# A change to a kernel

A Trainium2 kernel in Tile. Each change is traced through the code before it is run; then its result is given, and at the end why.

## The inputs

From the reference program:

~~~python
D_MODEL = 1024
BATCH = 1
SEQ = 1024
DEPTH = 1
GRID_W = 64
CTX_LEN = 256
A_HEAD_DIM = 64
A_HEADS = D_MODEL // A_HEAD_DIM
A_WIDTH = A_HEADS * A_HEAD_DIM
A_DECAY_LORA = 64
A_ICLR_LORA = 64
A_CONV = 3
R_QK_DIM = 256
R_HEADS = D_MODEL // R_QK_DIM
R_V_DIM = 2 * R_QK_DIM
R_QK_WIDTH = R_HEADS * R_QK_DIM
R_V_WIDTH = R_HEADS * R_V_DIM
R_CHUNK = 128
ROPE_BASE = 10000.0
NORM_EPS = 1e-6
A_GN_EPS = 64e-5
R_GN_EPS = 1e-5
L2_EPS = 1e-12
IN_SIZES = (3 * A_WIDTH, A_WIDTH, 2 * A_DECAY_LORA, 2 * A_ICLR_LORA,
            R_QK_WIDTH, R_QK_WIDTH, R_V_WIDTH, R_V_WIDTH, D_MODEL, D_MODEL)
N_IN = sum(IN_SIZES)
kernel_name = 'hybrid_rwkv7_retention_prefix_block'
_first_inputs = setup_inputs
_narrow_inputs = setup_inputs
~~~

The reference program's inputs, by name, type and shape:

~~~text
x: float32 [1, 1024, 1024]
c: float32 [1, 1024]
ctx: float32 [1, 256, 1024]
c_ctx: float32 [1024]
norm_w: float32 [1, 1024]
ada_w: float32 [1, 1024, 3072]
ada_b: float32 [1, 3072]
w_in: float32 [1, 1024, 12544]
a_conv: float32 [1, 3, 3072]
a_w_up: float32 [1, 2, 64, 1024]
a_w0: float32 [1, 2, 1024]
a_a_up: float32 [1, 2, 64, 1024]
a_a0: float32 [1, 2, 1024]
a_k_k: float32 [1, 1024]
a_k_a: float32 [1, 1024]
a_r_k: float32 [1, 16, 64]
a_ln_w: float32 [1, 1024]
a_ln_b: float32 [1, 1024]
a_w_out: float32 [1, 1024, 1024]
r_decay: float32 [1, 2, 4]
r_ln_w: float32 [1, 2048]
r_ln_b: float32 [1, 2048]
r_w_out: float32 [1, 2048, 1024]
w_out: float32 [1, 1024, 1024]
final_norm_w: float32 [1024]
~~~

## The kernel

This version passes the check below. Parts that the changes do not touch are left out, as marked.

~~~python
import math
from contextlib import ExitStack
import numpy as np
import concourse.bass as bass
from concourse import mybir
F32 = mybir.dt.float32
F32R = mybir.dt.float32r
AF = mybir.ActivationFunctionType
ALU = mybir.AluOpType
PSUM = bass.MemoryType.PSUM
DRAM = bass.MemoryType.DRAM
P = 128
D = 1024
KT = 8
CTX = 256
LAT = 1024
T = CTX + LAT
NPAIR = 8
C = 64
NU = T // C
NCU = CTX // C
RH = 4
NORM_EPS = 1e-6
A_GN_EPS = 64e-5
R_GN_EPS = 1e-5
L2_EPS = 1e-12
# ... lines 27 to 32 stand in the diff
URGENT = 3000
PV_C, PV_CC, PV_NW, PV_AB, PV_CV, PV_W0, PV_A0 = 0, 8, 16, 24, 48, 120, 136
PV_KK, PV_KA, PV_RK, PV_LW, PV_LB, PV_RLW, PV_RLB = 152, 160, 168, 176, 184, 192, 208
NPV = 224
BLOCKS = ((0, 256), (256, 512), (768, 512))
LBLOCKS = BLOCKS[1:]
def constants():
    f = np.float32
    ident = np.eye(P, dtype=f)
    ones_bd = np.kron(np.eye(2), np.ones((64, 64))).astype(f)
    s = np.arange(64)
    strict = (s[:, None] < s[None, :]).astype(f)
    incl = (s[:, None] <= s[None, :]).astype(f)
    mask = np.concatenate([np.concatenate([0.5 * incl, incl], 0), np.concatenate([incl, 0.5 * incl], 0),
                           np.concatenate([strict, strict], 0),
                           np.repeat([0.5, 1.0], 64)[:, None], np.repeat([1.0, 0.5], 64)[:, None]], 1).astype(f)
    eye32 = np.broadcast_to(np.eye(32, dtype=f).reshape(1, 1024), (P, 1024))
    freqs = 10000.0 ** (-np.arange(64, dtype=np.float64) / 64)
    fr = np.concatenate([freqs, freqs])
    sg = np.concatenate([np.ones(64), -np.ones(64)])
    rope = np.concatenate([
        np.cos(fr[:, None] * np.arange(16)), np.sin(fr[:, None] * np.arange(16)) * sg[:, None],
        np.cos(fr[:, None] * np.arange(64)), np.sin(fr[:, None] * np.arange(64)) * sg[:, None]], 1)
    rope = np.concatenate([rope, rope / 16.0], 1).astype(f)
    j = np.arange(P)[:, None]
    i = np.arange(P)[None, :]
    dist = np.concatenate([np.maximum(i - j, 0), np.maximum(j - i, 0), i >= j, j >= i], 1)
    iot = np.broadcast_to(np.concatenate([np.arange(P) + 1, P - np.arange(P)]), (P, 2 * P))
    kdec = np.stack([P - 1 - np.arange(P), np.arange(P)], 1)
    return {
        "k_ident": ident, "k_ones": ones_bd, "k_mask": mask,
        "k_eye32": eye32,
        "k_rope": rope, "k_dist": dist, "k_iota": iot, "k_kdec": kdec,
    }
def layout(inp):
    g = {k: np.asarray(v) for k, v in inp.items()}
    cols = [g["c"][0], g["c_ctx"], g["norm_w"][0], g["ada_b"][0], g["a_conv"][0], g["a_w0"][0],
            g["a_a0"][0], g["a_k_k"][0], g["a_k_a"][0], g["a_r_k"][0], g["a_ln_w"][0],
            g["a_ln_b"][0], g["r_ln_w"][0], g["r_ln_b"][0]]
    pv = np.concatenate([np.reshape(x, (-1, P)) for x in cols], 0).T
    def tiles(w):
        k, n = w.shape
        return w.reshape(k // P, P, n // P, P).transpose(2, 1, 0, 3)
    o = {
        "x": np.concatenate([g["ctx"][0], g["x"][0]], 0),
        "pv": pv,
# ... lines 79 to 83 left out
        "wa": tiles(g["a_w_out"][0]),
# ... lines 85 to 90 left out
    return {k: np.ascontiguousarray(v.astype(np.float32, copy=False)) for k, v in o.items()}
class Kern:
    def __init__(self, nc, tc, ins, out):
        self.nc, self.tc, self.ins, self.out = nc, tc, ins, out
# ... lines 95 to 97 left out
    def nm(self, s):
        self.n += 1
        return f"{s}_{self.n}"
    def run(self, upto=9):
        nc, tc, ins = self.nc, self.tc, self.ins
        with ExitStack() as ctx:
            cp = ctx.enter_context(tc.tile_pool(name="const", bufs=1))
            dp = ctx.enter_context(tc.tile_pool(name="scratch", bufs=1, space=DRAM))
            self.cp, self.dp = cp, dp
            def const(name, shape, src):
                t = cp.tile(shape, F32, name=name)
                nc.sync.dma_start(t, src)
                return t
            self.pv = const("pv", [P, NPV], ins["pv"])
            self.ident = const("ident", [P, P], ins["k_ident"])
            self.ones = const("ones", [P, P], ins["k_ones"])
            self.mask = const("mask", [P, 3 * C + 2], ins["k_mask"])
            self.ph = cp.tile([P, NPV], F32, name="ph")
            nc.gpsimd.tensor_scalar(self.ph, self.pv, 0.5, None, op0=ALU.mult)
            self.pc = cp.tile([P, NPAIR, 2, NU], F32, name="pc")
            self.eps = cp.tile([P, 4], F32, name="eps")
            for i, e in enumerate((NORM_EPS, A_GN_EPS, R_GN_EPS, L2_EPS)):
                nc.gpsimd.memset(self.eps[:, i:i + 1], e)
            dr = lambda name, shape: dp.tile(shape, F32, name=name)
            self.kcD = dr("kcD", [NPAIR, 2, P, CTX])
# ... lines 123 to 129 left out
            self.qD = dr("qD", [RH, P, 2, LAT])
            self.kD = dr("kD", [RH, P, 2, T])
            self.vD = dr("vD", [RH, T, 512])
# ... lines 133 to 135 left out
            self.orD = dr("orD", [16, P, LAT])
            with ExitStack() as c1:
                up = c1.enter_context(tc.tile_pool(name="u", bufs=1))
                self.uh = [up.tile([P, T], F32R, name=f"uh{k}") for k in range(KT)]
                self.ul = [up.tile([P, T], F32R, name=f"ul{k}") for k in range(KT)]
                with tc.tile_pool(name="w1a", bufs=2) as wp:
                    self.phase0()
                    if upto >= 1:
                        self.phase1a(wp)
# ... lines 145 to 150 left out
    def split(self, hi, lo, src, eng=None):
        nc = self.nc
        nc.scalar.copy(hi, src)
        (eng or nc.vector).tensor_tensor(lo, src, hi.bitcast(F32), op=ALU.subtract)
    def phase0(self):
        nc, tc, ins, pv = self.nc, self.tc, self.ins, self.pv
        with tc.tile_pool(name="p0", bufs=1) as p0, tc.tile_pool(name="p0x", bufs=3) as px, \
                tc.tile_pool(name="p0ps", bufs=2, space=PSUM) as pt, \
                tc.tile_pool(name="p0pa", bufs=1, space=PSUM) as pa:
# ... lines 160 to 163 left out
            nc.scalar.activation(sgm, pv[:, 0:16], AF.Tanh, scale=0.5)
            nc.vector.tensor_scalar(sgm, sgm, 1.0, None, op0=ALU.add)
# ... lines 166 to 169 left out
            for t in range(10):
                xt = px.tile([P, D], F32, tag="x", name=f"x{t}", bufs=10)
                nc.sync.dma_start(xt, ins["x"][t * P:(t + 1) * P, :])
                xs.append(xt)
            pr = pa.tile([P, 512], F32, name="ada_ps")
            for k in range(KT):
                aw = px.tile([P, 2 * D], F32, tag="aw", name=f"aw{k}", bufs=2)
                nc.sync.dma_start(aw, ins["ada_w"][k, :, 0:2 * D])
# ... lines 178 to 184 left out
            for t in range(10):
                nc.vector.tensor_scalar(xs[t], xs[t], ss[:, t:t + 1], None, op0=ALU.mult)
                for hh in range(2):
                    tp = pt.tile([P, 4, P], F32, tag="tp", name=f"tp{t}{hh}")
                    for k in range(4):
                        nc.tensor.transpose(tp[:, k, :], xs[t][:, (4 * hh + k) * P:(4 * hh + k + 1) * P], self.ident)
                    (nc.scalar.copy if hh else nc.vector.tensor_copy)(xnt[:, 4 * hh:4 * hh + 4, t * P:(t + 1) * P], tp)
            adr = px.tile([2, 4, 512], F32, tag="aw", name="adr", bufs=2)
            for q in range(4):
                nc.scalar.copy(adr[:, q, :], pr[32 * q:32 * q + 2, :])
            mp = pa.tile([P, 16, 2], F32, name="mod_ps")
            for q in range(4):
                for j in range(4):
                    nc.tensor.transpose(mp[:, 4 * q + j, :], adr[:, q, P * j:P * j + P], self.ident[0:2, 0:2])
            mod = p0.tile([P, 16, 2], F32, name="mod")
            ab = pv[:, PV_AB:PV_AB + 16].rearrange("p (k o) -> p k o", o=1).broadcast_to([P, 16, 2])
            nc.vector.tensor_tensor(mod, mp, ab, op=ALU.add)
            amul = p0.tile([P, 8, 2], F32, name="amul")
            nw = pv[:, PV_NW:PV_NW + 8].rearrange("p (k o) -> p k o", o=1).broadcast_to([P, 8, 2])
            nc.vector.tensor_scalar(amul, mod[:, 8:16, :], 1.0, None, op0=ALU.add)
            nc.vector.tensor_tensor(amul, amul, nw, op=ALU.mult)
            for k in range(KT):
                x, hi = xnt[:, k], self.uh[k]
                eng = nc.gpsimd if k % 2 else nc.vector
                for cc, a, b in ((1, 0, CTX), (0, CTX, T)):
                    scale, shift = amul[:, k, cc:cc + 1], mod[:, k, cc:cc + 1]
                    nc.scalar.activation(hi[:, a:b], x[:, a:b], AF.Identity, scale=scale, bias=shift)
                    eng.tensor_scalar(x[:, a:b], x[:, a:b], scale, shift, op0=ALU.mult, op1=ALU.add)
                nc.vector.tensor_tensor(self.ul[k], x, hi.bitcast(F32), op=ALU.subtract)
    def load_w(self, ct, pool):
        nc = self.nc
        raw = pool.tile([P, KT, P], F32, tag="wraw", name=f"wr{ct}", bufs=1)
        nc.sync.dma_start(raw, self.ins["w_in"][ct])
        hi = pool.tile([P, KT, P], F32R, tag="whi", name=f"wh{ct}", bufs=2)
        lo = pool.tile([P, KT, P], F32R, tag="wlo", name=f"wl{ct}", bufs=2)
        self.split(hi, lo, raw)
        return hi, lo
    def gemm(self, ct, blocks, pool, ps, evac):
        nc = self.nc
        hi, lo = self.load_w(ct, pool)
        for (t0, n) in blocks:
            acc = ps.tile([P, 512], F32, tag="gm", name=self.nm("gm"))
            for k in range(KT):
                nc.tensor.matmul(acc[:, :n], hi[:, k, :], self.uh[k][:, t0:t0 + n], start=(k == 0), stop=False)
                nc.tensor.matmul(acc[:, :n], hi[:, k, :], self.ul[k][:, t0:t0 + n], start=False, stop=False)
                nc.tensor.matmul(acc[:, :n], lo[:, k, :], self.uh[k][:, t0:t0 + n], start=False, stop=(k == KT - 1))
            evac(t0, n, acc[:, :n])
    def phase1a(self, wp):
        nc, tc, ins, pv = self.nc, self.tc, self.ins, self.pv
        with ExitStack() as c:
            l1 = c.enter_context(tc.tile_pool(name="lora", bufs=1, reuse_waits="tile"))
            self.sa = c.enter_context(tc.tile_pool(name="sta", bufs=1, reuse_waits="tile"))
            gps = c.enter_context(tc.tile_pool(name="gps1", bufs=4, space=PSUM, reuse_waits="tile"))
            self.aps = c.enter_context(tc.tile_pool(name="aps", bufs=3, space=PSUM, reuse_waits="tile"))
            self.tps = c.enter_context(tc.tile_pool(name="tps", bufs=1, space=PSUM, reuse_waits="tile"))
# ... lines 240 to 243 left out
            nc.sync.dma_start(self.rope, ins["k_rope"])
            self.l1 = l1
            self.lx = [[l1.tile([P, T], F32R, name=f"lx{w}{d}") for d in range(2)] for w in range(2)]
            for w, fn in ((0, AF.Tanh), (1, AF.Copy)):
                full = self.slot("lf")
                self.gemm(32 + w, BLOCKS, wp, gps, lambda t0, n, a: nc.scalar.activation(full[:, t0:t0 + n], a, fn))
                hi, lo = self.slot("lh", F32R)[:, :T], self.slot("ll", F32R)[:, :T]
                self.split(hi, lo, full[:, :T])
                for d in range(2):
                    rows = slice(64 * d, 64 * d + 64)
                    nc.gpsimd.tensor_copy(self.lx[w][d][0:64], hi[rows])
                    nc.gpsimd.tensor_copy(self.lx[w][d][64:128], lo[rows])
            fill = []
            sp = self.sa
            for h in range(RH):
                for part in range(2):
                    fill.append(lambda h=h, part=part: self.rope_proj(
                        34 + 2 * h + part, self.qD[h][:, part, :], part, 160, False, wp, gps, sp))
# ... lines 262 to 279 left out
    def slot(self, name, dt=F32):
        t = self.sa.tile([P, NU * (C + 1)], dt, tag="s", name=self.nm(name), bufs=10)
        return t
    def conv_proj(self, ct, wi, lat_only, wp, gps, name):
        nc, pv = self.nc, self.pv
# ... lines 285 to 300 left out
    def stage_a(self, p, wp, gps, bonus):
        nc, pv = self.nc, self.pv
# ... lines 303 to 316 left out
        for (t0, n) in BLOCKS:
# ... lines 318 to 325 left out
        for d in range(2):
            src = vc
            if d == 1:
                src = self.slot("vr")
                for a, b in ((0, CTX), (CTX, T)):
                    nc.gpsimd.tensor_copy(src[:, a:b], vc[:, a:b][:, ::-1])
            vt = self.slot("vt")
            for q in range(0, 10, 4):
                m = min(4, 10 - q)
                tp = self.tps.tile([P, 512], F32, tag="t", name=self.nm("vtp"))
# ... lines 336 to 338 left out
            v4 = vt[:, :T].rearrange("q (t h c) -> q t h c", h=2, c=C)
# ... lines 340 to 365 left out
    def stage_a_dir(self, p, d, kc, kk, rc, kds):
        nc, pv = self.nc, self.pv
# ... lines 368 to 377 left out
        for (t0, n) in BLOCKS:
# ... lines 379 to 383 left out
            dst = cs3[:, u0:u0 + nu, 1:C + 1]
            if d == 1:
                dst = dst[:, ::-1, ::-1]
# ... lines 387 to 399 left out
        kd = self.slot("kd")
# ... lines 401 to 415 left out
        kx = self.slot("kx")
# ... lines 417 to 429 left out
    def mm(self, *a, **k):
        return self.pin(self.nc.tensor.matmul(*a, **k))
    def pin(self, ins):
        if self.last_pe is not None:
            self.tc.add_manual_dep(ins.ins, self.last_pe, mybir.DependencyInfo(
# ... lines 435 to 437 left out
    def phase1b(self):
        nc, tc = self.nc, self.tc
        with ExitStack() as c:
            self.rw = c.enter_context(tc.tile_pool(name="rw", bufs=1, side="right", reuse_waits="tile"))
            self.pA = c.enter_context(tc.tile_pool(name="pA", bufs=3, space=PSUM, reuse_waits="tile"))
            self.pC = c.enter_context(tc.tile_pool(name="pC", bufs=2, space=PSUM, reuse_waits="tile"))
            self.pO = c.enter_context(tc.tile_pool(name="pO", bufs=1, space=PSUM, reuse_waits="tile"))
            self.gps = c.enter_context(tc.tile_pool(name="gps2", bufs=2, space=PSUM, reuse_waits="tile"))
            self.st = c.enter_context(tc.tile_pool(name="st1b", bufs=2, reuse_waits="tile"))
            self.wp = c.enter_context(tc.tile_pool(name="w1b", bufs=1, reuse_waits="tile"))
# ... lines 448 to 475 left out
    def load_job(self, job):
        size, cols = job
        hi = self.wp.tile([P, size, KT, P], F32R, tag=f"hi{size}", name=self.nm("wh"))
        lo = self.wp.tile([P, size, KT, P], F32R, tag=f"lo{size}", name=self.nm("wl"))
        v = len(cols[0]) == 2
        for i in range(size if v else len(cols)):
            src = self.ins["w_in"][cols[0][0] + i if v else cols[i][0]]
            for k in range(0, KT, 4):
                raw = self.rw.tile([P, 4, P], F32, tag="hn", name=self.nm("wraw"), bufs=3)
# ... lines 485 to 488 left out
    def filler(self, jobs):
        nxt = self.load_job(jobs[0])
        for n, (size, cols) in enumerate(jobs):
            hi, lo = nxt
            nxt = self.load_job(jobs[n + 1]) if n + 1 < len(jobs) else None
# ... lines 494 to 498 left out
    def gate_late(self, dst, silu, hi, lo):
        nc = self.nc
        for (t0, n) in LBLOCKS:
            acc = self.gps.tile([P, 512], F32, tag="gm", name=self.nm("gm"))
# ... lines 503 to 510 left out
    def gate_out(self, acc, dst, silu, sp):
        nc = self.nc
        st = sp.tile([P, 512], F32, tag="st", name=self.nm("gp"), bufs=2 + (sp is self.sa))
        nc.scalar.activation(st, acc, AF.Tanh, scale=0.5)
# ... lines 515 to 520 left out
    def v_proj(self, dst, hi, lo):
        nc = self.nc
        for t in range(0, 10, 2):
            acc = self.gps.tile([P, 2, 256], F32, tag="gm", name=self.nm("gv"))
# ... lines 525 to 535 left out
            st = self.st.tile([P, 2, 256], F32, tag="st", name=self.nm("vst"), bufs=2)
            nc.scalar.copy(st, acc)
            nc.sync.dma_start(dst[t * P:(t + 2) * P, :].rearrange("(i q) c -> q i c", q=P), st)
    def rope_proj(self, ct, dst, part, ro, with_ctx, wp, gps, sp):
# ... lines 540 to 548 left out
        def evac(t0, n, a):
            st = sp.tile([P, 512], F32, tag="st", name=self.nm("rp"), bufs=3)[:, :n]
# ... lines 551 to 565 left out
    def ada_gate(self, cb, pg):
        nc, ins = self.nc, self.ins
# ... lines 568 to 573 left out
        acc = pg.tile([P, 512], F32, tag="ps", name="gacc", bufs=6)
# ... lines 575 to 586 left out
            b = pg.tile([P, 512], F32, tag="ps", name=f"gb{q}", bufs=6)
# ... lines 588 to 614 left out
        for _ in self.inv:
            pass
    def load_k(self, dst, p, d, u0, rows=slice(0, P)):
        if u0 < NCU:
            self.nc.sync.dma_start(dst, self.kcD[p, d, rows].rearrange("p (u j) -> p u j", j=C))
        else:
            src = self.krD[p, d, rows, 0].rearrange("p (u j) -> p u j", j=C)
# ... lines 622 to 626 left out
    def inverses(self, n, subs):
# ... lines 628 to 630 left out
        def load(sub):
            kt = rw.tile([P, 4, C], F32, tag="kt", name=self.nm("kt"), bufs=2)
# ... lines 633 to 635 left out
        nxt = load(subs[0])
        yield
        for q in range(8):
            bk, kt = nxt
            if q < 7:
                nxt = load(subs[q + 1])
            pa = self.pA.tile([P, 4, C], F32, tag="A", name=self.nm("B"))
# ... lines 643 to 645 left out
            for b in (0, 64):
                for r in (0, 32):
                    rs = slice(b + r, b + r + 32)
# ... lines 649 to 655 left out
        tl = inv("TL")
        nc.sync.dma_start(tl, self.ins["k_eye32"].rearrange("p (a b) -> p a b", b=32))
        for j in range(31):
# ... lines 659 to 661 left out
            nc.vector.tensor_tensor(t3, et[:, j + 1:, j:j + 1].broadcast_to([P, n, m]),
                                    tl[:, j:j + 1, 0:m].broadcast_to([P, n, m]), op=ALU.mult)
            nc.vector.tensor_tensor(tl[:, j + 1:, 0:m], tl[:, j + 1:, 0:m], t3, op=ALU.subtract)
            if j % 5 == 4:
                yield
        td = inv("TD")
        for i in range(0, 32, 8):
            nc.vector.transpose(td.rearrange("p u i -> p i u")[:, i:i + 8], tl[:, i:i + 8])
        tn = inv("TN")
        for i in range(0, 32, 8):
            nc.vector.transpose(tn.rearrange("p u j -> p j u")[:, i:i + 8], tl.rearrange("p i j -> p j i")[:, i:i + 8])
        yield
        for q in range(2):
            ln = slice(16 * q, 16 * q + 16)
# ... lines 676 to 682 left out
            for b in (0, 64):
                nc.scalar.mul(t[b + 32:b + 64, :, 0:32], pi[b + 32:b + 64], -1.0)
            yield
# ... lines 686 to 690 left out
            for b in (0, 64):
                nc.vector.tensor_copy(t[b:b + 32, :, 0:32], tdq[b:b + 32])
                nc.scalar.copy(t[b:b + 32, :, 32:64], pi[b:b + 32])
                nc.gpsimd.memset(t[b + 32:b + 64, :, 0:32], 0.0)
            yield
    def chunk_loads(self, p, d, u0):
# ... lines 697 to 701 left out
        if u0 >= NCU:
            src = self.krD[p, d, :, 1].rearrange("p (u j) -> p u j", j=C)
            nc.sync.dma_start(ka[:, 1], src[:, u0 - NCU:u0 - NCU + 4, :])
        return bk, ka, u0 < NCU
    def chunk_mats(self, loads):
# ... lines 707 to 709 left out
        strict = lambda va: self.mask[va, 2 * C:3 * C].rearrange("p (o c) -> p o c", o=1).broadcast_to([64, 4, C])
        if ctx:
            pk = self.pA.tile([P, 4, C], F32, tag="A", name=self.nm("A"))
            for i in range(4):
                for h, ch, va in self.HEADS:
                    self.mm(pk[va, i, :], bk[ch, i, C - C * h:2 * C - C * h], ka[ch, 2 * h, i, :], start=True, stop=True)
            for h, ch, va in self.HEADS:
                nc.vector.tensor_tensor(ka[va, 2 * h], pk[va], strict(va), op=ALU.mult)
        else:
            aa = rw.tile([P, 2, 4, C], F32, tag="aa", name=self.nm("aa"), bufs=4)
            for h, ch, va in self.HEADS:
                pa = self.pA.tile([P, 4, 2, C], F32, tag="A", name=self.nm("A"))
                for i in range(4):
                    self.mm(pa[:, i], bk[ch, i, :], ka[ch, h:h + 2, i, :], start=True, stop=True)
                m = self.mask[:, C * h:C * h + C].rearrange("p (o c) -> p o c", o=1).broadcast_to([P, 4, C])
                nc.vector.tensor_tensor(aa[:, h], pa[:, :, 1 - h], m, op=ALU.mult)
                nc.vector.tensor_tensor(ka[va, 2 * h], pa[va, :, h], strict(va), op=ALU.mult)
        pt = self.pA.tile([P, 4, 2 * C], F32, tag="A", name=self.nm("bt"))
        for i in range(4):
            self.pin(nc.tensor.transpose(pt[:, i, :], bk[:, i, :], self.ident))
        bt = rw.tile([P, 4, 2 * C], F32, tag="bt", name=self.nm("bt"), bufs=4)
        for h in range(2):
            nc.scalar.mul(bt[:, :, C * h:C * h + C], pt[:, :, C * h:C * h + C], self.mask[:, 3 * C + h:3 * C + h + 1])
        return ka, aa, bt
    def chain_step(self, chains, sv, uv, extra):
# ... lines 735 to 740 left out
        for ci, (ka, bt, t2, i) in enumerate(chains):
            for h, ch, va in self.HEADS:
                self.mm(px[ch, ci, :], ka[:, 2 * h, i, :], sv[:, h, ci, :], start=True, stop=True)
        xs = rw.tile([P, n, C], F32, tag="xs", name=self.nm("xs"), bufs=1)
        with self.tc.high_priority(offset=URGENT):
            nc.scalar.mul(xs, px, -1.0)
# ... lines 747 to 749 left out
        for ci, (ka, bt, t2, i) in enumerate(chains):
            for h, ch, va in self.HEADS:
                self.mm(pu[ch, ci, :], t2[ch], xs[ch, ci, :], start=True, stop=True)
        with self.tc.high_priority(offset=URGENT):
            for h, ch, va in self.HEADS:
                (nc.scalar.copy if h else nc.vector.tensor_copy)(uv[ch, h], pu[ch])
# ... lines 756 to 758 left out
    def chain_state(self, chains, pcs, sv, uv, new):
# ... lines 760 to 762 left out
        for h, ch, va in self.HEADS:
            nc.gpsimd.tensor_tensor(sp[ch], sv[ch, h], pcs[ch].broadcast_to([64, n, C]), op=ALU.mult)
        ps = self.pC.tile([P, n, C], F32, tag="C", name=self.nm("S"))
        for ci, (ka, bt, t2, i) in enumerate(chains):
            for h, ch, va in self.HEADS:
                self.mm(ps[ch, ci, :], bt[:, i, C * h:C * h + C], uv[:, h, ci, :], start=True, stop=True)
        with self.tc.high_priority(offset=URGENT):
            for ci in range(n):
                for h, ch, va in self.HEADS:
                    nc.vector.scalar_tensor_tensor(new(h, ci)[ch], ps[ch, ci, :], pcs[ch, ci, :], sp[ch, ci, :],
                                                   op0=ALU.mult, op1=ALU.add)
    def load_v(self, dsts, p, d, u0, n):
        for dst in dsts:
            for h, ch, va in self.HEADS:
                self.nc.sync.dma_start(dst(h)[va], self.vtD[p, d, h][:, u0:u0 + n, :])
    def step_inv(self, n=1):
        for _ in range(n):
            next(self.inv, None)
    def chain_ctx(self, pd, t2):
        nc, rw = self.nc, self.rw
        new = lambda tag: rw.tile([P, 2, 4, C], F32, tag=tag, name=self.nm(tag), bufs=2)
        p0 = pd[0][0]
        def values(s):
            vals[s] = new("sv"), new("uv")
            for t in vals[s]:
                for h, ch, va in self.HEADS:
                    src = self.vtD[p0:p0 + 2, :, h, :, s, :].rearrange("p d q c -> q p d c")
                    nc.sync.dma_start(t[va, h].rearrange("q (p d) c -> q p d c", d=2), src)
# ... lines 791 to 793 left out
        for x in pd + [None]:
            nx = self.chunk_loads(*x, 0) if x else None
            if ld:
                self.fill(2.0)
                mats.append(self.chunk_mats(ld))
# ... lines 799 to 801 left out
        for s in range(4):
# ... lines 803 to 805 left out
            chains = [(ka, bt, t2[:, 4 * ci + s, :], s) for ci, (ka, aa, bt) in enumerate(mats)]
            pcs = self.pc[:, p0:p0 + 2, :, s:s + 1].rearrange("q p d o -> q (p d) o")
            share = self.chain_step(chains, sv, uv, (self.step_inv, self.step_inv))
            if s < 3:
                dst = lambda h, ci: vals[s + 1][0][:, h, ci, :]
            else:
                end = rw.tile([P, 4, C], F32, tag="xs", name=self.nm("send"), bufs=1)
                dst = lambda h, ci: end[:, ci, :]
            self.chain_state(chains, pcs, sv, uv, dst)
# ... lines 815 to 818 left out
    def chain_lat(self, p, t2, mats):
        nc, rw = self.nc, self.rw
        oT = rw.tile([P, LAT], F32, tag="oT", name=self.nm("oT"), bufs=1)
        new = lambda tag: rw.tile([P, 2, 2, 4, C], F32, tag=tag, name=self.nm(tag), bufs=2)
        def values(b):
            r = new("sv"), new("uv")
# ... lines 825 to 830 left out
        for b in range(4):
            u0 = NCU + 4 * b
            nxt, loads = [], {}
# ... lines 834 to 838 left out
            def mat(d):
                if d in loads:
                    nxt.append(self.chunk_mats(loads[d]))
            svt, uvt = vals[b]
            po = self.pO.tile([P, 2, 4, C], F32, tag="O", name=self.nm("O"))
            for i in range(4):
                s = 4 * b + i
                sv, uv = svt[:, :, :, i, :], uvt[:, :, :, i, :]
                chains = [(ka, bt, t2[b // 2][:, 4 * (2 * (b % 2) + d) + i, :], i)
                          for d, (ka, aa, bt) in enumerate(mats)]
# ... lines 849 to 857 left out
                    pcs = self.pc[:, p, :, u0 + i:u0 + i + 1]
                    self.chain_state(chains, pcs, sv, uv, lambda h, ci: nx[:, h, ci, :])
                for d, (ka, aa, bt) in enumerate(mats):
                    for h, ch, va in self.HEADS:
                        self.mm(po[ch, d, i, :], sv[ch, h, d, :], ka[ch, 1, i, :], start=True, stop=False)
                    for h, ch, va in self.HEADS:
                        self.mm(po[ch, d, i, :], uv[:, h, d, :], aa[:, h, i, :], start=False, stop=True)
                if i < 3:
                    self.fill(share)
            f = oT[:, 256 * b:256 * b + 256]
            r = oT[:, LAT - 256 * b - 256:LAT - 256 * b][:, ::-1]
            pf = po[:, 0].rearrange("p a c -> p (a c)")
            pr = po[:, 1].rearrange("p a c -> p (a c)")
            if b < 2:
                nc.scalar.copy(f, pf)
                nc.scalar.copy(r, pr)
            else:
                nc.vector.tensor_tensor(f, pf, f, op=ALU.add)
                nc.vector.tensor_tensor(r, pr, r, op=ALU.add)
            self.fill(share)
            mats = nxt
        nc.sync.dma_start(self.oD[p], oT)
        return mats
    def phase2(self):
        nc, tc = self.nc, self.tc
# ... lines 883 to 900 stand in the diff
        raw, hi, lo = tile("raw", F32, 2), tile("hi", F32R, 3), tile("lo", F32R, 3)
        self.nc.sync.dma_start(raw, src)
        for k in range(0, kt, kt // 4):
            ks = slice(k, k + kt // 4)
# ... lines 905 to 911 stand in the diff
        return hl
    def prod(self, acc, w, a, first, last):
        hi, lo = w
        n = len(a)
        for k, x in enumerate(a):
            self.nc.tensor.matmul(acc, hi[:, k, :], x[:, 0], start=first and k == 0, stop=False)
            self.nc.tensor.matmul(acc, hi[:, k, :], x[:, 1], start=False, stop=False)
            self.nc.tensor.matmul(acc, lo[:, k, :], x[:, 0], start=False, stop=last and k == n - 1)
    def out_a(self, ps):
        nc = self.nc
        for t0 in (0, 512):
# ... lines 923 to 929 stand in the diff
                nc.sync.dma_start(self.maD[m][:, t0:t0 + 512], ma)
    def rwkv_norm(self, p, t0, ps):
# ... lines 932 to 938 stand in the diff
        nc.vector.scalar_tensor_tensor(x, pm, -1.0 / 64, x, op0=ALU.mult, op1=ALU.add)
        sq = self.wp.tile([P, 512], F32, tag="sq", name=self.nm("sq"), bufs=1)
        nc.scalar.activation(sq, x, AF.Square)
        pq = psum("va")
        nc.tensor.matmul(pq, self.ones, sq, start=True, stop=True)
        nc.scalar.activation(sq, pq, AF.Ln, bias=self.eps[:, 1:2], scale=1.0 / 64)
        nc.scalar.activation(sq, sq, AF.Exp, scale=-0.5)
        nc.vector.tensor_tensor(x, x, sq, op=ALU.mult)
        nc.vector.tensor_scalar(x, x, col(PV_LW), col(PV_LB), op0=ALU.mult, op1=ALU.add)
        for src, op in ((self.bonD, ALU.add), (self.gD, ALU.mult)):
            t = self.wp.tile([P, 512], F32, tag="ma", name=self.nm("bg"), bufs=2)
            nc.sync.dma_start(t, src[p][:, t0:t0 + 512])
            nc.gpsimd.tensor_tensor(x, x, t, op=op)
        hl = self.ap.tile([P, 2, 512], F32R, tag=f"a{p}", name=self.nm("act"), bufs=1)
        self.split(hl[:, 0], hl[:, 1], x)
        return hl
    def retention(self):
        nc, re, ins = self.nc, self.re, self.ins
        one = lambda name, shape: re.tile(shape, F32, name=name)
        rd = one("rd", [1, 8])
        nc.sync.dma_start(rd, ins["rdec"])
        lg = one("lg", [P, 8])
        lg1 = one("lg1", [P, 8])
        nc.gpsimd.partition_broadcast(lg1, rd, channels=P)
        nc.scalar.activation(lg, lg1, AF.Exp)
        nc.vector.tensor_scalar(lg, lg, -1.0, None, op0=ALU.mult)
        cd = one("cd", [P, 8])
        nc.scalar.activation(cd, lg, AF.Exp, scale=float(P))
        kdt = one("kdt", [P, 2])
        nc.sync.dma_start(kdt, ins["k_kdec"])
        dist = one("dist", [P, 4, P])
# ... lines 970 to 1090 stand in the diff
        tile = lambda shape, tag, bufs=1, dt=F32: ac.tile(shape, dt, tag=tag, name=self.nm(tag), bufs=bufs)
        psum = lambda n, name: ps.tile([P, n], F32, tag="ps", name=self.nm(name), bufs=6)
        fn = tile([P, D], "fn")
        nc.sync.dma_start(fn, ins["fnw"].broadcast_to([P, D]))
        self.gate = tile([P, D], "gate")
        for t0 in (0, 512):
            orr = early if t0 == 0 else [self.act(self.orD, k, t0, f"a{k}") for k in range(8)]
            orr += [self.act(self.orD, k, t0, f"or{k}", ac) for k in range(8, 16)]
            mg = []
            for m in range(8):
                pr = psum(512, "yr")
                for g in (0, 8):
                    self.prod(pr, self.weights(ins["wr"][m][:, g:g + 8], 8), orr[g:g + 8], g == 0, g == 8)
                ma, mb = tile([P, 512], "ma", 2), tile([P, 512], "mb", 2)
                nc.sync.dma_start(ma, self.maD[m][:, t0:t0 + 512])
                nc.sync.dma_start(mb, self.mbD[m][:, t0:t0 + 512])
                nc.vector.scalar_tensor_tensor(mb, mb, 1.0, pr, op0=ALU.add, op1=ALU.mult)
                nc.vector.tensor_tensor(ma, ma, mb, op=ALU.add)
                hl = tile([P, 2, 512], f"mg{m}", 1, F32R)
                self.split(hl[:, 0], hl[:, 1], ma)
                mg.append(hl)
            if t0 == 0:
                self.ada_gate(ac, ps)
                nc.scalar.preload_act_table_set("natural_log_exp_and_others")
            xr, ss = [], []
            for t in range(4):
                x = tile([P, D], f"x{t}")
                nc.sync.dma_start(x, ins["x"][CTX + t0 + P * t:CTX + t0 + P * t + P, :])
                xr.append(x)
                ss.append(tile([P, 6], f"ss{t}"))
            for q in range(4):
                cols = slice(256 * q, 256 * q + 256)
                w = [self.weights(ins["wo"][:, g:g + 4, cols], 4) for g in (0, 4)]
                for t in range(4):
                    acc = psum(256, "po")
                    for k in range(8):
                        ah, al = mg[k][:, 0, P * t:P * t + P], mg[k][:, 1, P * t:P * t + P]
                        hi, lo = w[k // 4][0][:, k % 4, :], w[k // 4][1][:, k % 4, :]
                        nc.tensor.matmul(acc, ah, hi, start=(k == 0), stop=False)
                        nc.tensor.matmul(acc, ah, lo, start=False, stop=False)
                        nc.tensor.matmul(acc, al, hi, start=False, stop=(k == 7))
                    tm = tile([P, 256], "tm", 2)
                    nc.vector.tensor_tensor(tm, acc, self.gate[:, cols], op=ALU.mult)
                    nc.vector.tensor_tensor(xr[t][:, cols], xr[t][:, cols], tm, op=ALU.add)
                    sq = tile([P, 256], "sq", 2)
                    nc.scalar.activation(sq, xr[t][:, cols], AF.Square, accum_out=ss[t][:, q:q + 1])
            for t in range(4):
                st = ss[t]
                nc.vector.tensor_reduce(st[:, 4:5], st[:, 0:4], axis=mybir.AxisListType.X, op=ALU.add)
                nc.scalar.activation(st[:, 5:6], st[:, 4:5], AF.Ln, bias=self.eps[:, 0:1], scale=1.0 / D)
                nc.scalar.activation(st[:, 5:6], st[:, 5:6], AF.Exp, scale=-0.5)
                for a in (0, 512):
                    o = slice(a, a + 512)
                    nc.vector.scalar_tensor_tensor(xr[t][:, o], xr[t][:, o], st[:, 5:6], fn[:, o], op0=ALU.mult, op1=ALU.mult)
                nc.sync.dma_start(self.out[t0 + P * t:t0 + P * t + P, :], xr[t])
def kernel(**inputs):
# ... lines 1147 to 1151 left out
    ins = {k[3:]: nc.dram_tensor(k, v.shape, F32, kind="ExternalInput").ap() for k, v in arrays.items()}
    out = nc.dram_tensor("out_0", (LAT, D), F32, kind="ExternalOutput").ap()
    with tile.TileContext(nc, schedule_with_timeline_sim=True) as tc:
        Kern(nc, tc, ins, out).run()
    r = run_bass_kernel_spmd(nc, [arrays], core_ids=[0])
    return np.asarray(r.results[0]["out_0"]).reshape(1, LAT, D)
~~~

## The check

Each version is built for the chip and then run in the instruction-level simulator with its race detector on. The run must end, and the outputs must be finite and agree with the reference within bounds. A version can fail by a data race, a semaphore race, a deadlock, NaN or inf, wrong values, a read of memory that it has not written, or a refusal by the build. The simulator fills memory that was never written with NaN and refuses most reads of bytes that still belong to an earlier tile. Tile gives a tile its slot at its first write; tiles of one tag take their slots in the order in which the code first writes them, while other ready work may be reordered; a deadlock over slots is found when the kernel is built.

## Change 1, to the kernel above

~~~diff
--- before.py
+++ after.py
@@ -27,6 +27,8 @@
 CDEC = math.exp(-0.5)
 EARLY = 6
 LAG = 2
+VR, VT, RS, KX, QX, SS, SH, PB, ON = 1, 11, 5, 3, 2, 6, 5, 9, 3
+WR, WH, AR = 2, 3, 1
 RES = 2
 TAIL = 0
 HEAD_FILL = 28.0
@@ -883,18 +885,28 @@
         with ExitStack() as c:
             pool = lambda name, **k: tc.tile_pool(name=name, bufs=1, reuse_waits="tile", **k)
             self.ap = c.enter_context(pool("acts"))
-            self.wp = c.enter_context(pool("wout"))
             ps = c.enter_context(pool("psA", space=PSUM))
             with ExitStack() as c2:
+                self.wp = c2.enter_context(pool("wa"))
                 self.re = c2.enter_context(pool("re"))
                 self.pR = c2.enter_context(pool("pR", space=PSUM))
                 tc.keep_in_program_order(nc.scalar.preload_act_table_set("natural_log_exp_and_others"))
                 self.retention()
                 self.out_a(ps)
                 early = [self.act(self.orD, k, 0, f"a{k}") for k in range(8)]
+            self.wp = c.enter_context(pool("wout"))
             ac = c.enter_context(pool("act3"))
             ps = c.enter_context(pool("psB", space=PSUM))
             self.phase3(early, ac, ps)
+    def weights_a(self, src):
+        out = []
+        for g in (0, 4):
+            raw, hi, lo = [self.wp.tile([P, 4, P], dt, tag=tag, name=self.nm(tag), bufs=bufs) for tag, dt, bufs in
+                           (("raw", F32, WR), ("hi", F32R, WH), ("lo", F32R, WH))]
+            self.nc.sync.dma_start(raw, src[:, g:g + 4])
+            self.split(hi, lo, raw)
+            out.append((hi, lo))
+        return out
     def weights(self, src, kt):
         n = 1024 // kt
         tile = lambda tag, dt, bufs: self.wp.tile([P, kt, n], dt, tag=tag, name=self.nm(tag), bufs=bufs)
@@ -905,7 +917,7 @@
             self.split(hi[:, ks], lo[:, ks], raw[:, ks])
         return hi, lo
     def act(self, src, k, t0, tag, pool=None):
-        raw = self.ap.tile([P, 512], F32, tag="ar", name=self.nm("ar"), bufs=2)
+        raw = self.ap.tile([P, 512], F32, tag="ar", name=self.nm("ar"), bufs=AR)
         self.nc.sync.dma_start(raw, src[k][:, t0:t0 + 512])
         hl = (pool or self.ap).tile([P, 2, 512], F32R, tag=tag, name=self.nm("act"), bufs=1)
         self.split(hl[:, 0], hl[:, 1], raw)
@@ -923,7 +935,8 @@
             oa = [self.rwkv_norm(k, t0, ps) for k in range(8)]
             for m in range(8):
                 pa = ps.tile([P, 512], F32, tag="ps", name=self.nm("ya"), bufs=2)
-                self.prod(pa, self.weights(self.ins["wa"][m], 8), oa, True, True)
+                for g, w in enumerate(self.weights_a(self.ins["wa"][m])):
+                    self.prod(pa, w, oa[4 * g:4 * g + 4], g == 0, g == 1)
                 ma = self.wp.tile([P, 512], F32, tag="ma", name=self.nm("ma"), bufs=2)
                 nc.sync.dma_start(ma, self.maD[m][:, t0:t0 + 512])
                 nc.vector.scalar_tensor_tensor(ma, ma, 1.0, pa, op0=ALU.add, op1=ALU.mult)
@@ -932,7 +945,7 @@
         nc = self.nc
         col = lambda base: self.ph[:, base + p:base + p + 1]
         psum = lambda name: ps.tile([P, 512], F32, tag="ps", name=self.nm(name), bufs=2)
-        x = self.ap.tile([P, 512], F32, tag="ar", name=self.nm("ar"), bufs=2)
+        x = self.ap.tile([P, 512], F32, tag="ar", name=self.nm("ar"), bufs=AR)
         nc.sync.dma_start(x, self.oD[p][:, t0:t0 + 512])
         pm = psum("mu")
         nc.tensor.matmul(pm, self.ones, x, start=True, stop=True)
@@ -970,121 +983,171 @@
         nc.sync.dma_start(dist.rearrange("p a b -> p (a b)"), ins["k_dist"])
         io = one("io", [P, 2, P])
         nc.sync.dma_start(io.rearrange("p a b -> p (a b)"), ins["k_iota"])
-        self.tails = []
+        self.tails, self.lg, self.cd = [], lg, cd
+        fwd = iter(())
         for h in range(RH):
-            self.ret_head(h, lg, cd, kdt, dist, io)
+            dec = self.ret_decay(h, lg, kdt, dist, io)
+            vt, pb, fw = {}, {}, []
+            for _ in self.ret_back(h, dec, vt, pb, fw):
+                next(fwd, None)
+            for _ in fwd:
+                pass
+            fwd = self.ret_fwd(h, dec, vt, pb, fw)
+        for _ in fwd:
+            pass
         for t in self.tails:
             next(t)
-    def ret_head(self, h, lg, cd, kdt, dist, io):
-        nc, re, ins, pv = self.nc, self.re, self.ins, self.pv
-        tl = lambda tag, shape, bufs: re.tile(shape, F32, tag=tag, name=self.nm(tag), bufs=bufs)
-        qd = tl("qd", [P, 2, P], 2)
-        kd = tl("kd", [P, 2], 2)
-        md = tl("md", [P, 2, P], 2)
+    def rt(self, tag, shape, bufs, dt=F32):
+        return self.re.tile(shape, dt, tag=tag, name=self.nm(tag), bufs=bufs)
+    def rpsum(self, name, shape=(P, 512)):
+        return self.pR.tile(list(shape), F32, tag="R", bufs=6, name=self.nm(name))
+    def ret_decay(self, h, lg, kdt, dist, io):
+        nc = self.nc
+        qd, kd, md = self.rt("qd", [P, 2, P], 2), self.rt("kd", [P, 2], 2), self.rt("md", [P, 2, P], 1)
         for d in range(2):
             lgd = lg[:, 4 * d + h:4 * d + h + 1]
             nc.scalar.activation(kd[:, d:d + 1], kdt[:, d:d + 1], AF.Exp, scale=lgd)
             nc.scalar.activation(qd[:, d, :], io[:, d, :], AF.Exp, scale=lgd)
             nc.scalar.activation(md[:, d, :], dist[:, d, :], AF.Exp, scale=lgd)
         nc.gpsimd.tensor_tensor(md, md, dist[:, 2:4, :], op=ALU.mult)
-        mk = tl("mk", [P, P], 2)
+        mk = self.rt("mk", [P, P], 2)
         nc.gpsimd.tensor_tensor(mk, md[:, 0, :], md[:, 1, :], op=ALU.add)
-        vt = {}
-        for c in (0, 4, 3, 2, 1):
-            v = tl("vt", [P, 2, 512], 6)
-            nc.sync.dma_start(v, self.vD[h].rearrange("(t q) c -> q t c", q=P)[:, 2 * c:2 * c + 2])
-            vt[2 * c], vt[2 * c + 1] = v[:, 0], v[:, 1]
-        def keys(c):
-            kt = tl("rs", [P, 2, 256], 8)
-            nc.sync.dma_start(kt, self.kD[h][:, :, 256 * c:256 * c + 256])
-            tp = self.pR.tile([P, 2, 256], F32, tag="R", bufs=6, name=self.nm("ktp"))
-            for t in range(2):
-                for k in range(2):
-                    nc.tensor.transpose(tp[:, t, P * k:P * k + P], kt[:, k, P * t:P * t + P], self.ident)
-            out = []
-            for d in range(2):
-                x = tl(f"kx{d}", [P, 2, 256], 5 if d == 0 else 2)
-                nc.scalar.mul(x, tp, kd[:, d:d + 1])
-                out.append(x)
-            return out
-        def state(x, c, old, d, tag, bufs):
-            new = tl(tag, [P, 2, 512], bufs)
+        return qd, kd, mk
+    def ret_vals(self, h, vt, c):
+        raw = self.rt("vr", [P, 512], VR)
+        self.nc.sync.dma_start(raw, self.vD[h][P * c:P * c + P, :])
+        vt[c] = self.rt("vt", [P, 2, 512], VT, F32R)
+        self.split(vt[c][:, 0], vt[c][:, 1], raw)
+    def ret_load(self, src, o):
+        t = self.rt("rs", [P, 2, 256], RS)
+        self.nc.sync.dma_start(t, src[:, :, o:o + 256])
+        return t
+    def ret_keys(self, kt, kd, dirs):
+        nc = self.nc
+        tp = self.rpsum("ktp", (P, 2, 256))
+        for t in range(2):
             for k in range(2):
-                a = self.pR.tile([P, 512], F32, tag="R", bufs=6, name=self.nm("st"))
-                nc.tensor.matmul(a, x[d][:, c % 2, P * k:P * k + P], vt[c], start=True, stop=True)
-                if old is None:
-                    nc.scalar.copy(new[:, k, :], a)
-                else:
-                    nc.vector.scalar_tensor_tensor(new[:, k, :], old[:, k, :], cd[:, 4 * d + h:4 * d + h + 1], a,
-                                                   op0=ALU.mult, op1=ALU.add)
-            return new
-        kx = {0: keys(0)}
-        bw = state(kx[0], 1, None, 1, "sb", 9)
-        sb = {9: state(kx[0], 0, bw, 1, "sb", 9)}
-        fw = state(kx[0], 0, None, 0, "sf", 2)
-        fw = state(kx[0], 1, fw, 0, "sf", 2)
-        for c in range(9, 2, -1):
+                nc.tensor.transpose(tp[:, t, P * k:P * k + P], kt[:, k, P * t:P * t + P], self.ident)
+        out = []
+        for d in dirs:
+            x = self.rt("kx", [P, 2, 2, 256], KX, F32R)
+            nc.scalar.mul(x[:, 0], tp, kd[:, d:d + 1])
+            nc.vector.scalar_tensor_tensor(x[:, 1], tp, kd[:, d:d + 1], x[:, 0].bitcast(F32), op0=ALU.mult, op1=ALU.subtract)
+            out.append(x)
+        return out
+    def ret_queries(self, qt, qd, dst):
+        nc = self.nc
+        w = qd.rearrange("p (a b i) -> p a b i", a=1, b=1).broadcast_to([P, 2, 2, P])
+        v4 = lambda t: t.rearrange("p a (b i) -> p a b i", b=2)
+        nc.gpsimd.tensor_tensor(v4(dst), v4(qt), w, op=ALU.mult)
+        x = self.rt("qx", [P, 2, 2, 256], QX, F32R)
+        self.split(x[:, 0], x[:, 1], dst)
+        return x
+    def mm3(self, acc, a, b, first, last):
+        mm = self.nc.tensor.matmul
+        mm(acc, a[0], b[:, 0], start=first, stop=False)
+        mm(acc, a[0], b[:, 1], start=False, stop=False)
+        mm(acc, a[1], b[:, 0], start=False, stop=last)
+    def ret_state(self, h, d, x, vt, c, old, split=True):
+        nc = self.nc
+        new, hls = [], []
+        for k in range(2):
+            a = self.rpsum("st")
+            ks = slice(P * k, P * k + P)
+            self.mm3(a, (x[:, 0, c % 2, ks], x[:, 1, c % 2, ks]), vt[c], True, True)
+            n = self.rt("s", [P, 512], SS)
+            if old is None:
+                nc.scalar.copy(n, a)
+            else:
+                nc.vector.scalar_tensor_tensor(n, old[0][k], self.cd[:, 4 * d + h:4 * d + h + 1], a, op0=ALU.mult, op1=ALU.add)
+            new.append(n)
+            if split:
+                hl = self.rt("sh", [P, 2, 512], SH, F32R)
+                self.split(hl[:, 0], hl[:, 1], n, nc.gpsimd if k else nc.vector)
+                hls.append(hl)
+        return new, hls
+    def ret_read(self, po, qx, c, st, last):
+        cols = slice(P * (c % 2), P * (c % 2) + P)
+        for k in range(2):
+            self.mm3(po, (qx[:, 0, k, cols], qx[:, 1, k, cols]), st[1][k], k == 0, last and k == 1)
+    def ret_back(self, h, dec, vt, pb, fw):
+        nc = self.nc
+        qd, kd, mk = dec
+        kt = self.ret_load(self.kD[h], 0)
+        for c in (1, 0):
+            self.ret_vals(h, vt, c)
+        k1, k0 = self.ret_keys(kt, kd, (1, 0))
+        bw = self.ret_state(h, 1, k1, vt, 1, None, False)
+        bw = self.ret_state(h, 1, k1, vt, 0, bw)
+        f = self.ret_state(h, 0, k0, vt, 0, None, False)
+        fw.append(self.ret_state(h, 0, k0, vt, 1, f))
+        yield
+        for c in range(9, 1, -1):
             if c % 2:
-                kx[c // 2] = keys(c // 2)
-            sb[c - 1] = state(kx[c // 2], c, sb[c], 1, "sb", 9)
+                kt, qt = self.ret_load(self.kD[h], P * c - P), self.ret_load(self.qD[h], P * c - P - CTX)
+                for i in (c, c - 1):
+                    self.ret_vals(h, vt, i)
+                k1, = self.ret_keys(kt, kd, (1,))
+                qx = self.ret_queries(qt, qd[:, 1, :], qt)
+            po = self.rpsum("ro")
+            self.ret_read(po, qx, c, bw, True)
+            pb[c] = self.rt("pb", [P, 512], PB)
+            nc.scalar.copy(pb[c], po)
+            if c > 2:
+                bw = self.ret_state(h, 1, k1, vt, c, bw)
+            yield
+    def ret_fwd(self, h, dec, vt, pb, fw):
+        nc = self.nc
+        qd, kd, mk = dec
+        st = fw[0]
         for c in range(2, 10):
             if c % 2 == 0:
-                if c == 2:
-                    kx[1] = kx.get(1) or keys(1)
-                t0 = P * c - CTX
-                qt = tl("rs", [P, 2, 256], 8)
-                nc.sync.dma_start(qt, self.qD[h][:, :, t0:t0 + 256])
-                kt = tl("rs", [P, 2, 256], 8)
-                nc.sync.dma_start(kt, self.kD[h][:, :, P * c:P * c + 256])
-                qx = []
-                for d in range(2):
-                    x = tl("rs", [P, 2, 256], 8)
-                    w = qd[:, d, :].rearrange("p (a b i) -> p a b i", a=1, b=1).broadcast_to([P, 2, 2, P])
-                    nc.gpsimd.tensor_tensor(x.rearrange("p a (b i) -> p a b i", b=2),
-                                            qt.rearrange("p a (b i) -> p a b i", b=2), w, op=ALU.mult)
-                    qx.append(x)
+                kt, qt = self.ret_load(self.kD[h], P * c), self.ret_load(self.qD[h], P * c - CTX)
+                k0, = self.ret_keys(kt, kd, (0,))
+                qx = self.ret_queries(qt, qd[:, 0, :], self.rt("rs", [P, 2, 256], RS))
             cols = slice(P * (c % 2), P * (c % 2) + P)
-            ps = self.pR.tile([P, P], F32, tag="R", bufs=6, name=self.nm("sc"))
+            ps = self.rpsum("sc", (P, P))
             for k in range(2):
                 nc.tensor.matmul(ps, kt[:, k, cols], qt[:, k, cols], start=(k == 0), stop=(k == 1))
-            sc = tl("sc", [P, P], 3)
+            sc = self.rt("sc", [P, P], 2)
             nc.vector.tensor_tensor(sc, ps, mk, op=ALU.mult)
-            po = self.pR.tile([P, 512], F32, tag="R", bufs=6, name=self.nm("ro"))
-            for k in range(2):
-                nc.tensor.matmul(po, qx[1][:, k, cols], sb[c][:, k, :], start=(k == 0), stop=False)
-            for k in range(2):
-                nc.tensor.matmul(po, qx[0][:, k, cols], fw[:, k, :], start=False, stop=False)
-            nc.tensor.matmul(po, sc, vt[c], start=False, stop=True)
-            nxt = self.ret_norm(h, P * c - CTX, po, tl)
+            sx = self.rt("sx", [P, 2, P], 2, F32R)
+            self.split(sx[:, 0], sx[:, 1], sc)
+            po = self.rpsum("ro")
+            self.ret_read(po, qx, c, st, False)
+            self.mm3(po, (sx[:, 0], sx[:, 1]), vt[c], False, True)
+            nxt = self.ret_norm(h, P * c - CTX, po, pb[c])
             next(nxt)
             self.tails.append(nxt)
             if len(self.tails) > LAG:
                 next(self.tails.pop(0))
             if c < 9:
-                fw = state(kx[c // 2], c, fw, 0, "sf", 2)
-    def ret_norm(self, h, t0, po, tl):
+                st = self.ret_state(h, 0, k0, vt, c, st)
+            yield
+    def ret_norm(self, h, t0, po, pb):
         nc, pv = self.nc, self.pv
-        st = tl("bst", [P, 6], 4)
-        nc.vector.bn_stats(st, po)
-        mv = tl("bmv", [P, 4], 4)
+        on = self.rt("on", [P, 512], ON)
+        nc.vector.tensor_tensor(on, po, pb, op=ALU.add)
+        st = self.rt("bst", [P, 6], 4)
+        nc.vector.bn_stats(st, on)
+        mv = self.rt("bmv", [P, 4], 4)
         nc.vector.bn_aggr(mv[:, 0:2], st)
         nc.scalar.activation(mv[:, 2:3], mv[:, 1:2], AF.Ln, bias=self.eps[:, 2:3])
         nc.scalar.activation(mv[:, 2:3], mv[:, 2:3], AF.Exp, scale=-0.5)
-        on = tl("on", [P, 512], 3)
-        nc.vector.tensor_scalar(on, po, mv[:, 0:1], mv[:, 2:3], op0=ALU.subtract, op1=ALU.mult)
+        nc.vector.tensor_scalar(on, on, mv[:, 0:1], mv[:, 2:3], op0=ALU.subtract, op1=ALU.mult)
         yield
-        gr = tl("gr", [P, 4, P], 2)
+        gr = self.rt("gr", [P, 4, P], 2)
         nc.sync.dma_start(gr, self.grD[4 * h:4 * h + 4].rearrange("v p t -> p v t")[:, :, t0:t0 + P])
-        pt = self.pR.tile([P, 4, P], F32, tag="R", bufs=6, name=self.nm("ot"))
+        pt = self.rpsum("ot", (P, 4, P))
         for v in range(4):
             nc.tensor.transpose(pt[:, v, :], on[:, P * v:P * v + P], self.ident)
-        y = tl("y", [P, 4, P], 2)
+        y = on.rearrange("p (v t) -> p v t", v=4)
         for v in range(4):
             b = 4 * h + v
             nc.scalar.activation(y[:, v, :], pt[:, v, :], AF.Identity, scale=self.ph[:, PV_RLW + b:PV_RLW + b + 1],
                                  bias=self.ph[:, PV_RLB + b:PV_RLB + b + 1])
         nc.gpsimd.tensor_tensor(y, y, gr, op=ALU.mult)
-        nc.gpsimd.dma_start(self.orD[4 * h:4 * h + 4].rearrange("v p t -> p v t")[:, :, t0:t0 + P], y)
+        nc.sync.dma_start(self.orD[4 * h:4 * h + 4].rearrange("v p t -> p v t")[:, :, t0:t0 + P], y)
         yield
     def phase3(self, early, ac, ps):
         nc, ins = self.nc, self.ins
~~~

### Trace

1. Hunks in order.
- Constants: slot counts, with `VT` = 11, `RS` = 5, `KX` = 3, `QX` = 2, `SS` = 6, `SH` = 5, `PB` = 9, `ON` = 3, plus `WR, WH, AR` = 2, 3, 1.
- `phase2`: the weight pool is now `wa` inside the inner stack; `wout` opens after it closes. `weights_a` loads half matrices.
- `act` and `rwkv_norm`: tag `ar` falls to one slot.
- `out_a`: two `prod` calls with k groups 0 to 3 and 4 to 7.
- `retention`: a backward generator for head h interleaved with the forward generator of head h-1.
- The helpers: hi/lo F32R operands, tags `vr`, `vt`, `rs`, `kx`, `qx`, `s`, `sh`, `pb`, `sx`, and PSUM tag `R`.
- `ret_norm`: adds `pb`, normalises into `on`, and reuses `on` as `y`; the store moves to the sync queue.

2. Does SBUF still fit? Bytes per partition.
- Const pool: 896 + 512 + 512 + 800 + 896 + 1280 + 32 = 4928.
- Acts: 2048 + 8 x 4096 = 34816.
- `wa`: raw 4096, hi and lo 12288, `ma` 4096, `sq` 2048, together 22528.
- `re`: singles 3232, `qd` 2048, `kd` 64, `md` 1024, `mk` 1024, `vr` 2048, `vt` 45056, `rs` 10240, `kx` 12288, `qx` 8192, `s` 12288, `sh` 20480, `pb` 18432, `sc` 1024, `sx` 2048, `on` 6144, statistics 256, `gr` 4096, together 149984.
- The total is 212256. The Trainium skill's SBUF page leaves about 208 KiB, 212992 bytes. It fits by about 600 bytes on the printed tiles; any unprinted tile in the outer pools is not counted.

3. Are the half products right? `prod` with g=0 passes `first` true, `last` false; with g=1 the reverse. Start comes once at k=0 and stop once at the final k. `src[:, g:g + 4]` for g in 0, 4 matches `oa[4 * g:4 * g + 4]` for g in 0, 1. Correct. Tag `ar` with one slot: in `rwkv_norm`, x ends at the split before the next p. No hold crosses.

4. Indices. Backward c=9: keys at 128*9-128 = 1024, to 1280, the end of `kD`; queries at 1024-256 = 768, to 1024. `c % 2` = 1 picks chunk 9. Backward c=8 reuses them with index 0. Forward c=2 loads keys at 256 and queries at 0. The last back state is built at c=3 and read at c=2. The recurrence matches the old `sb`: init takes chunk 1, then 0, and the result is read at c=9.

5. Interleaving. `ret_back` yields once after its init, then once for each c from 9 to 2. For head 1: init, forward 2 of head 0, back 9, forward 3, back 8, forward 4, and so on. `ret_fwd(0)` is a generator that has traced nothing while head 1's init is traced.

6. Does `vt` fit in 11? At head 1's init, head 0 holds chunks 2 to 9, which is 8; chunks 1 and 0 of head 1 make 10. After forward 2, 7 held plus 9 and 8 is 9. At back 7: held 9 to 5 is 5, plus four is 9. At back 3: 1 plus 8 is 9. It fits.

7. `rs`: forward keeps kt and qt across two steps; back adds two, giving 4; forward's own third gives 3. Within 5. `kx`: init takes 2 with no forward key tile live; later it is one and one. `qx`: one each. `pb`: head 0 holds 8, forward 2 frees one, back 9 takes one. `qd` and `mk`: two heads live, two slots. All of these stay within their counts.

8. `s`, with 6 slots: what is live during head 1's init? Head 0's forward state `fw[0]` is two tiles. Their reader is `nc.vector.scalar_tensor_tensor(n, old[0][k], ...)` in `ret_state` at forward c=2, traced after the init. So 2 are held.
- `bw` first call, old None: 2 more, total 4.
- `bw` second call: k=0 takes the fifth and frees the first old tile; k=1 likewise. Total 4 afterwards. The new pair is read as `old` at back c=9.
- `f = self.ret_state(h, 0, k0, vt, 0, None, False)`: two more, total 6.
- `fw.append(self.ret_state(h, 0, k0, vt, 1, f))`, k=0: `n` is a seventh tile, written by the instruction that reads `f[0][0]`.

9. Can any of the six be released first?
- `f[0][0]` is read by the blocked instruction itself; `f[0][1]` by the k=1 twin, which writes a still later `s` tile.
- Head 1's two `bw` tiles are read at back c=9 by an instruction that first writes its own `s` tile, later in tag order.
- Head 0's two forward tiles are read at forward c=2 by an instruction that also first writes a later `s` tile.

Every releasing instruction therefore needs an `s` slot after the blocked one. Reordering of ready work does not help, because tiles of one tag are first written in code order. The cycle closes on every schedule.

10. Head 0's own init has no older forward state: 2 + 2 + 1 = 5, so the block first appears at head 1.

11. `sh`, 5 slots: at the same place head 0's forward pair, head 1's `bw` pair and the new pair make 6. Their reads are the matmuls of `ret_read`, which take no new `sh`, so head 0's c=2 reads could be moved ahead. This one is only tight. It comes with the same init, after the `s` block.

12. Remaining places. `vr` with one slot ends at its split. PSUM `R`: six tiles, and each accumulator is evacuated within its step; `po` is drained by the add into `on`. `on` with 3: two delayed tails (`LAG`) plus the current one; the third is added before the oldest is popped, and that pop comes before the next `on`. It fits. The add in `ret_norm` reads `po` from PSUM and `pb` from SBUF, so there is one PSUM input. The x lo part reads `tp` in PSUM and `x[:, 0]` in SBUF, also legal. `split` on gpsimd takes SBUF sources only.

13. Weighing: arithmetic, indices and operands hold. Space is close but fits on what is printed. The certain fault is tag `s` needing seven live tiles with six slots at head 1's init. The forecast is a deadlock over slots, found when the kernel is built.

Verdict before the run: it deadlocks (chance of passing: 6 in 100).

### Result

The version deadlocked.

~~~text
DeadlockException: Deadlock detected!
Tile gr_3330_23392 (needed by I-23393, InstDMACopy from kernel.py::1140) is waiting for a slot of tag 'gr' of pool 're' (bufs=2); all of that tag's slots are held by gr_3269_23179, gr_3301_23290.
Tile kd_3428_23739 (needed by I-23741, InstActivation from kernel.py::1009) is waiting for a slot of tag 'kd' of pool 're' (bufs=2); all of that tag's slots are held by kd_3042_22457, kd_3168_22854.
Tile qd_3427_23738 (needed by I-23742, InstActivation from kernel.py::1010) is waiting for a slot of tag 'qd' of pool 're' (bufs=2); all of that tag's slots are held by qd_3041_22456, qd_3167_22853.
Tile md_3693_24651 (needed by I-24654, InstActivation from kernel.py::1011) is waiting for a slot of tag 'md' of pool 're' (bufs=1); all of that tag's slots are held by md_3429_23740.
Tile mk_3430_23748 (needed by I-23749, InstTensorTensor from kernel.py::1014) is waiting for a slot of tag 'mk' of pool 're' (bufs=2); all of that tag's slots are held by mk_3044_22466, mk_3170_22863.
Tile s_3194_22934 (needed by I-22935, InstTensorScalarPtr from kernel.py::1062) is waiting for a slot of tag 's' of pool 're' (bufs=6); all of that tag's slots are held by s_3068_22537, s_3071_22546, s_3184_22904, s_3187_22913, s_3190_22922, s_3192_22928.
Tile rs_3277_23210 (needed by I-23211, InstDMACopy from kernel.py::1023) is waiting for a slot of tag 'rs' of pool 're' (bufs=5); all of that tag's slots are held by rs_3199_22948, rs_3200_22950, rs_3256_23135, rs_3257_23137, rs_3260_23147.
Tile qx_3261_23149 (needed by I-23150, InstTensorCopy from kernel.py::155) is waiting for a slot of tag 'qx' of pool 're' (bufs=2); all of that tag's slots are held by qx_3204_22962, qx_3226_23033.
Tile sc_3235_23063 (needed by I-23064, InstMatmult from kernel.py::1111) is waiting for a slot of tag 'R' of pool 'pR' (bufs=6); all of that tag's slots are held by st_3193_22930, st_3196_22939, st_3212_22992, st_3215_23001, st_3229_23045, st_3232_23054.
[cut]
~~~

## Trying a fix

Step 8 found it: `s_3194` waits while all six `s` slots are held, the pairs likely being head 0's forward, head 1's `bw` and `f`. One repair is to supply a seventh slot within SBUF; step 11's `sh` count pays if the forward split waits until `ret_fwd`.

~~~diff
--- before.py
+++ after.py
@@ -28,5 +28,5 @@
 EARLY = 6
 LAG = 2
-VR, VT, RS, KX, QX, SS, SH, PB, ON = 1, 11, 5, 3, 2, 6, 5, 9, 3
+VR, VT, RS, KX, QX, SS, SH, PB, ON = 1, 11, 5, 3, 2, 7, 4, 9, 3
 WR, WH, AR = 2, 3, 1
 RES = 2
@@ -1081,5 +1081,5 @@
         bw = self.ret_state(h, 1, k1, vt, 0, bw)
         f = self.ret_state(h, 0, k0, vt, 0, None, False)
-        fw.append(self.ret_state(h, 0, k0, vt, 1, f))
+        fw.append(self.ret_state(h, 0, k0, vt, 1, f, False))
         yield
         for c in range(9, 1, -1):
@@ -1101,4 +1101,8 @@
         qd, kd, mk = dec
         st = fw[0]
+        for k, n in enumerate(st[0]):
+            hl = self.rt("sh", [P, 2, 512], SH, F32R)
+            self.split(hl[:, 0], hl[:, 1], n, nc.gpsimd if k else nc.vector)
+            st[1].append(hl)
         for c in range(2, 10):
             if c % 2 == 0:
~~~

Seven `s` slots hold three pairs plus the tile being written. With the forward split moved to `ret_fwd`, `sh` holds one forward and one backward pair, and each pair is read before its successor is written, so four suffice. Space becomes 212256 + 2048 - 4096 = 210208 bytes, below 212992. The other tags fit in program order. Unprinted tiles and a second fault behind the deadlock remain the risks, and the balance favours a pass. Chance of passing: 83 in 100.

The patched version passed the check.

The run confirms that the patched version builds and agrees with the reference; it was not run on a chip. The patch cures the fault and keeps the interleaving of heads. It gives up the forward split during the opening and one `sh` slot: a head's initial forward pair is now split only when `ret_fwd` starts. Neither the seventh `s` slot nor the `sh` change was tested alone, and the byte total rests on printed tiles only.

## Why change 1 failed

The deciding rule is that tiles of one tag are first written in code order, so a reader that must first write a later tile of its tag cannot free a slot for an earlier one. It comes from the check's description. Before the change `ret_head` finished one head's states before the next, and tags `sf` and `sb`, with two and nine slots, kept the directions apart.

On a chip. The build stops while the instructions are being ordered, so no program exists and nothing reaches a chip.

The trace in hindsight. The forecast was right, and steps 8 and 9 decided it. The byte sum of step 2 recounts to 212256, leaving about 600, though it rested on printed tiles only. Step 10 (five tiles at head 0) agrees with the message, whose stuck tile is head 1's. Step 11 called `sh` only tight, since head 0's c=2 reads could go ahead. The first result supports that: tag `R` had moved on to `st_3212` and was waiting at `sc_3235`, both later than that step's `ro`. The patched version removes that tightness by splitting the forward pair later.

To carry over. When generators interleave two loop iterations over one tag, count the live tiles where the new iteration's setup meets the old one's carried state. Then check whether each holder's remaining reads wait, themselves or through other work, for the write of the waiting tile or of a later one of that tag.
